# Retimed DeltaNet side chains: gate sums, key/query convolutions, block inverse copies and value waits

A Trainium2 kernel in Tile, reviewed for correctness before it was run.

## The reference

~~~python
import jax, jax.numpy as jnp
from jax import lax
import numpy as np
D_MODEL = 1024
BATCH = 1
SEQ = 256
DEPTH = 2
CHUNK = 64
N_MIXERS = 2
D_FF = 256 * ((8 * D_MODEL // 3 + 255) // 256)
RMS_EPS = 1e-6
L2_EPS = 1e-6
SC_WIDTH = 3
GDN_HEAD_DIM = 128
GDN_K_HEADS = D_MODEL // 128
GDN_V_HEADS = 2 * GDN_K_HEADS
GDN_KEY_DIM = GDN_K_HEADS * GDN_HEAD_DIM
GDN_VAL_DIM = GDN_V_HEADS * GDN_HEAD_DIM
GDN_CONV_WIDTH = 4
GDN_CONV_DIM = 2 * GDN_KEY_DIM + GDN_VAL_DIM
GDN_IN_DIM = GDN_CONV_DIM + GDN_VAL_DIM + 2 * GDN_V_HEADS
N_SC_LAYERS = (DEPTH + 1) // 2
N_GDN_LAYERS = DEPTH // 2
N_NORMS = 6
kernel_name = "hybrid_shortconv_gdn_macaron_trunk"
def rms_norm(x, g):
    xf = x.astype(jnp.float32)
    y = xf * lax.rsqrt(jnp.mean(xf * xf, axis=-1, keepdims=True) + RMS_EPS)
    return (y * g.astype(jnp.float32)).astype(x.dtype)
def causal_depthwise_conv(x, w):
    k, c = w.shape
    return lax.conv_general_dilated(
        x, w[:, None, :].astype(x.dtype), window_strides=(1,), padding=[(k - 1, 0)],
        dimension_numbers=("NWC", "WIO", "NWC"), feature_group_count=c)
def swiglu(x, w_gate_up, w_down):
    gate, up = jnp.split(x @ w_gate_up, 2, axis=-1)
    return (jax.nn.silu(gate) * up) @ w_down
def short_conv_mixer(x, w_in, conv_w, w_out):
    b, c, v = jnp.split(x @ w_in, 3, axis=-1)
    y = b * causal_depthwise_conv(c * v, conv_w)
    return y @ w_out
def l2norm(x):
    return x * lax.rsqrt(jnp.sum(x * x, axis=-1, keepdims=True) + L2_EPS)
def chunk_gated_delta_rule(q, k, v, g, beta):
    bsz, nh, t, dk = q.shape
    dv = v.shape[-1]
    n = t // CHUNK
    q = q * (dk ** -0.5)
    def rs(a):
        return a.reshape(bsz, nh, n, CHUNK, *a.shape[3:])
    q, k, v, g, beta = rs(q), rs(k), rs(v), rs(g), rs(beta)
    g = jnp.cumsum(g, axis=-1)
    k_beta = k * beta[..., None]
    v_beta = v * beta[..., None]
    idx = jnp.arange(CHUNK)
    causal = idx[:, None] >= idx[None, :]
    strict = idx[:, None] > idx[None, :]
    decay = jnp.exp(jnp.where(causal, g[..., :, None] - g[..., None, :], -jnp.inf))
    a = jnp.where(strict, jnp.einsum("bhncd,bhnsd->bhncs", k_beta, k) * decay, 0.0)
    eye = jnp.eye(CHUNK, dtype=q.dtype)
    t_inv = lax.linalg.triangular_solve(eye + a, jnp.broadcast_to(eye, a.shape),
                                        left_side=True, lower=True)
    u = jnp.einsum("bhncs,bhnse->bhnce", t_inv, v_beta)
    w = jnp.einsum("bhncs,bhnsd->bhncd", t_inv, k_beta * jnp.exp(g)[..., None])
    qk = jnp.where(causal, jnp.einsum("bhncd,bhnsd->bhncs", q, k) * decay, 0.0)
    q_g = q * jnp.exp(g)[..., None]
    g_last = g[..., -1]
    k_tail = k * jnp.exp(g_last[..., None] - g)[..., None]
    def step(state, inp):
        q_g_n, qk_n, u_n, w_n, k_tail_n, gl_n = inp
        v_new = u_n - jnp.einsum("bhcd,bhde->bhce", w_n, state)
        o = jnp.einsum("bhcd,bhde->bhce", q_g_n, state) + jnp.einsum("bhcs,bhse->bhce", qk_n, v_new)
        state = state * jnp.exp(gl_n)[..., None, None] + jnp.einsum("bhcd,bhce->bhde", k_tail_n, v_new)
        return state, o
    xs = tuple(jnp.moveaxis(a_, 2, 0) for a_ in (q_g, qk, u, w, k_tail, g_last))
    s0 = jnp.zeros((bsz, nh, dk, dv), dtype=q.dtype)
    _, o = lax.scan(step, s0, xs)
    return jnp.moveaxis(o, 0, 2).reshape(bsz, nh, t, dv)
def gated_deltanet_mixer(x, w_in, conv_w, a_log, dt_bias, norm_w, w_out):
    bsz, t, _ = x.shape
    proj = x @ w_in
    qkv, z, b, a = jnp.split(proj, [GDN_CONV_DIM, GDN_CONV_DIM + GDN_VAL_DIM,
                                    GDN_CONV_DIM + GDN_VAL_DIM + GDN_V_HEADS], axis=-1)
    qkv = jax.nn.silu(causal_depthwise_conv(qkv, conv_w))
    q, k, v = jnp.split(qkv.astype(jnp.float32), [GDN_KEY_DIM, 2 * GDN_KEY_DIM], axis=-1)
    rep = GDN_V_HEADS // GDN_K_HEADS
    q = jnp.repeat(l2norm(q.reshape(bsz, t, GDN_K_HEADS, GDN_HEAD_DIM)), rep, axis=2)
    k = jnp.repeat(l2norm(k.reshape(bsz, t, GDN_K_HEADS, GDN_HEAD_DIM)), rep, axis=2)
    v = v.reshape(bsz, t, GDN_V_HEADS, GDN_HEAD_DIM)
    beta = jax.nn.sigmoid(b.astype(jnp.float32))
    g = -jnp.exp(a_log.astype(jnp.float32)) * jax.nn.softplus(
        a.astype(jnp.float32) + dt_bias.astype(jnp.float32))
    o = chunk_gated_delta_rule(q.transpose(0, 2, 1, 3), k.transpose(0, 2, 1, 3),
                               v.transpose(0, 2, 1, 3), g.transpose(0, 2, 1),
                               beta.transpose(0, 2, 1))
    o = o.transpose(0, 2, 1, 3)
    o = o * lax.rsqrt(jnp.mean(o * o, axis=-1, keepdims=True) + RMS_EPS) * norm_w.astype(jnp.float32)
    o = o * jax.nn.silu(z.astype(jnp.float32).reshape(bsz, t, GDN_V_HEADS, GDN_HEAD_DIM))
    return o.reshape(bsz, t, GDN_VAL_DIM).astype(x.dtype) @ w_out
def setup_inputs(seed: int = 0) -> dict:
    key = jax.random.key(seed)
    ks = jax.random.split(key, 16)
    f32 = jnp.float32
    d = D_MODEL
    x = jax.random.normal(ks[0], (BATCH, SEQ, d), f32)
    norm_g = 1.0 + 0.02 * jax.random.normal(ks[1], (DEPTH, N_NORMS, d), f32)
    ffn_w_gate_up = jax.random.normal(ks[2], (DEPTH, 2, d, 2 * D_FF), f32) * d ** -0.5
    ffn_w_down = jax.random.normal(ks[3], (DEPTH, 2, D_FF, d), f32) * D_FF ** -0.5
    sc_w_in = jax.random.normal(ks[4], (N_SC_LAYERS, d, 3 * d), f32) * d ** -0.5
    sc_conv_w = jax.random.normal(ks[5], (N_SC_LAYERS, SC_WIDTH, d), f32) * SC_WIDTH ** -0.5
    sc_w_out = jax.random.normal(ks[6], (N_SC_LAYERS, d, d), f32) * d ** -0.5
    gdn_w_in = jax.random.normal(ks[7], (N_GDN_LAYERS, d, GDN_IN_DIM), f32) * d ** -0.5
    gdn_conv_w = jax.random.normal(ks[8], (N_GDN_LAYERS, GDN_CONV_WIDTH, GDN_CONV_DIM), f32) * GDN_CONV_WIDTH ** -0.5
    gdn_a_log = jnp.log(jax.random.uniform(ks[9], (N_GDN_LAYERS, GDN_V_HEADS), f32, 1.0, 16.0))
    gdn_dt_bias = 1.0 + 0.1 * jax.random.normal(ks[10], (N_GDN_LAYERS, GDN_V_HEADS), f32)
    gdn_norm_w = 1.0 + 0.02 * jax.random.normal(ks[11], (N_GDN_LAYERS, GDN_HEAD_DIM), f32)
    gdn_w_out = jax.random.normal(ks[12], (N_GDN_LAYERS, GDN_VAL_DIM, d), f32) * GDN_VAL_DIM ** -0.5
    return {"x": x, "norm_g": norm_g, "ffn_w_gate_up": ffn_w_gate_up, "ffn_w_down": ffn_w_down,
            "sc_w_in": sc_w_in, "sc_conv_w": sc_conv_w, "sc_w_out": sc_w_out,
            "gdn_w_in": gdn_w_in, "gdn_conv_w": gdn_conv_w, "gdn_a_log": gdn_a_log,
            "gdn_dt_bias": gdn_dt_bias, "gdn_norm_w": gdn_norm_w, "gdn_w_out": gdn_w_out}
def reference(x, norm_g, ffn_w_gate_up, ffn_w_down, sc_w_in, sc_conv_w, sc_w_out,
              gdn_w_in, gdn_conv_w, gdn_a_log, gdn_dt_bias, gdn_norm_w, gdn_w_out):
    h = x
    for i in range(DEPTH):
        g = norm_g[i]
        ff = swiglu(rms_norm(h, g[0]), ffn_w_gate_up[i, 0], ffn_w_down[i, 0])
        h = h + 0.5 * rms_norm(ff, g[1])
        m_in = rms_norm(h, g[2])
        j = i // N_MIXERS
        if i % N_MIXERS == 0:
            mix = short_conv_mixer(m_in, sc_w_in[j], sc_conv_w[j], sc_w_out[j])
        else:
            mix = gated_deltanet_mixer(m_in, gdn_w_in[j], gdn_conv_w[j], gdn_a_log[j],
                                       gdn_dt_bias[j], gdn_norm_w[j], gdn_w_out[j])
        h = h + rms_norm(mix, g[3])
        ff = swiglu(rms_norm(h, g[4]), ffn_w_gate_up[i, 1], ffn_w_down[i, 1])
        h = h + 0.5 * rms_norm(ff, g[5])
    return h
_drawn_inputs = setup_inputs
def setup_inputs(seed=0):
    import zlib
    import numpy as np
    out = dict(_drawn_inputs(seed))
    spreads = {}
    factors = {'gdn_dt_bias': 57.936, 'gdn_norm_w': 25.236, 'gdn_a_log': 8.0}
    for name, (base, spread) in spreads.items():
        noise = np.random.default_rng([zlib.crc32(name.encode()), seed]).standard_normal(out[name].shape)
        drawn = base * np.exp(spread * noise) if base else spread * noise
        out[name] = __import__('jax').numpy.asarray(drawn.astype(out[name].dtype))
    for name, factor in factors.items():
        out[name] = (out[name] * factor).astype(out[name].dtype)
    return out
~~~

## The kernel before

This version passed the check below.

Parts that the change does not touch are left out, as marked.

~~~python
from contextlib import ExitStack, nullcontext
import concourse.bass as bass
import concourse.tile as tile
from concourse import mybir
from concourse._compat import with_exitstack
F32 = mybir.dt.float32
F32R = mybir.dt.float32r
AF = mybir.ActivationFunctionType
ALU = mybir.AluOpType
PSUM = bass.MemoryType.PSUM
P = 128
T = 256
NT = 2
D = 1024
KD = D // P
DFF = 2816
NSLAB = DFF // 256
NVH = 16
NG = 4
B32 = 32
EPS = 1e-6
LAG = 6
SPLIT = 1024
HEAD = 2
NW = 8
NRAW = 3
NSMALL = 22
NBIG = 8
NROW = 3
KQ_WAIT = 3
INV_WAIT = 37
V_WAIT = 4
SCAN_WAIT = 2
ORD = "00111222"
GORD = "00012222"
GSPLIT = 1024
TPOS = 1
DEFER = 4
ZW1 = 3
ZW2 = 2
SC0 = 3
WARM = 10
GUACT = 1
@with_exitstack
def trunk_kernel(ctx: ExitStack, tc: tile.TileContext, x, norm_g, w_gu, w_dn, sc_in, sc_cw, sc_out,
                 gdn_h0, gdn_h1, gdn_a0, gdn_a1, gdn_a2, gdn_v, gdn_z, gdn_cw, gdn_al, gdn_dt, gdn_nw, gdn_out, eye, upper, slower, out, stop=None):
    nc = tc.nc
    V, S, G, PE = nc.vector, nc.scalar, nc.gpsimd, nc.tensor
    const = ctx.enter_context(tc.tile_pool(name="const", bufs=1))
    wp = ctx.enter_context(tc.tile_pool(name="wp", bufs=NW))
    rp = ctx.enter_context(tc.tile_pool(name="rp", bufs=NRAW))
    hp = ctx.enter_context(tc.tile_pool(name="hp", bufs=NSMALL))
    bp = ctx.enter_context(tc.tile_pool(name="bp", bufs=NBIG))
    sp = ctx.enter_context(tc.tile_pool(name="sp", bufs=2))
    ps_acc = ctx.enter_context(tc.tile_pool(name="ps_acc", bufs=4, space=PSUM))
    ps = ctx.enter_context(tc.tile_pool(name="ps", bufs=4, space=PSUM))
    h = [const.tile([P, D], F32, name=f"h{t}") for t in range(NT)]
    ident = const.tile([P, P], F32, name="ident")
    g_in = sp.tile([P, D], F32, name="gamma", tag="row", bufs=NROW)
    nc.scalar.dma_start(g_in[0:1, :], norm_g[0, 0].unsqueeze(0))
    nc.scalar.dma_start(ident, eye)
    for t in range(NT):
        for r in (slice(0, 512), slice(512, D)):
            nc.sync.dma_start(h[t][:, r], x[t][:, r])
    tri_u = const.tile([P, P], F32, name="tri_u")
    tri_s = const.tile([P, P], F32, name="tri_s")
    mhalf = const.tile([P, 8], F32, name="mhalf")
    G.memset(mhalf, -0.5)
    phalf = const.tile([P, 4], F32, name="phalf")
    G.memset(phalf, 0.5)
    ones = sp.tile([P, T], F32, name="hf")
    G.memset(ones[0:1, 0:P], 1.0)
    def gamma_row(layer, j):
        g = row("gamma")
        with tc.issue_after(loads[16]):
            nc.sync.dma_start(g, norm_g[layer, j].partition_broadcast(P))
        return g
    class Ticker:
        def __init__(self):
            self.now, self.chains = 0, []
        def start(self, gen, delay=0):
            self.chains.append([self.now + delay, gen])
        def tick(self):
            self.now += 1
# ... lines 85 to 91 left out
    def unit(src, split=SPLIT, after=None, spare=False):
        n = src.shape[-1]
        raw = big([P, n], F32, "raw") if spare else rp.tile([P, n], F32, name="raw")
        loads.append(nc.sync.dma_start(raw, src).ins)
        hi = wp.tile([P, n], F32R, name="whi")
        lo = wp.tile([P, n], F32R, name="wlo")
        for c in range(0, n, split):
            r = slice(c, min(n, c + split))
            with tc.issue_after(after[0]) if after else nullcontext():
                S.activation(hi[:, r], raw[:, r], AF.Copy)
# ... lines 102 to 104 left out
    def row(name):
        return sp.tile([P, D], F32, name=name, tag="row", bufs=NROW)
    def slab(shape, dtype, name):
        return hp.tile(shape, dtype, name=name, tag="slab")
    def big(shape, dtype, name):
        return bp.tile(shape, dtype, name=name, tag="big")
    marks, newest, loads = {}, [None], []
    def load_slab(src, width=SPLIT, order=None, spare=0):
        us = []
        for q in range(src.shape[0]):
            us.append(unit(src[q], width, marks[0][int(order[q])] if order else None, q < spare))
        return us
    def rstd_of(parts, each=None):
        n = len(parts)
        ss = sp.tile([P, 3], F32, name="ss", bufs=4)
        for i, src in enumerate(parts):
            junk = sp.tile([P, 512], mybir.dt.bfloat16, name="junk", bufs=1)
            sq = S.activation(junk[:, 0:src.shape[-1]], src, AF.Square, scale=1.0 / 32.0, accum_out=ss[:, i:i + 1])
            if each is not None:
                each(i)
        if n == 3:
            G.tensor_scalar(ss[:, 1:2], ss[:, 0:1], ss[:, 1:2], None, ALU.add)
        r = sp.tile([P, 1], F32, name="rstd", bufs=4)
        G.tensor_scalar(r, ss[:, n - 1:n], ss[:, n - 2:n - 1], EPS, ALU.add, ALU.add)
        G.tensor_tensor(r, r, mhalf[:, 0:1], ALU.pow)
        return r, sq.ins
    HALVES = (slice(0, 512), slice(512, D))
    def halves(ap):
        return [ap[:, r] for r in HALVES]
    def pre_norm(t, xh, xl, g, rs=None, after=None):
# ... lines 135 to 140 left out
        def turn(after=None):
            for b, o in enumerate(halves(xs)):
                pt = ps.tile([P, 4, P], F32, name="mm")
# ... lines 144 to 151 left out
    def post_norm(t, acc, g, dst=None):
# ... lines 153 to 162 left out
        for r in HALVES:
            st = V.scalar_tensor_tensor(h[t][:, r], u[:, r], rstd, h[t][:, r], ALU.mult, ALU.add).ins
            if dst is not None:
                nc.sync.dma_start(dst[:, r], h[t][:, r])
        return sq, st
    both = []
    def new_xT():
        x2 = sp.tile([P, KD, 2, NT, P], F32R, name="x2", bufs=1)
        both.append(x2)
        return x2[:, :, 0].rearrange("p k t q -> p t k q"), x2[:, :, 1].rearrange("p k t q -> p t k q")
    def act_group(pt, w, t, xh, xl, defer=0, ks=None):
        per = KD // len(w)
        width = w[0][0].shape[-1] // per
        def part(k):
            c = slice((k % per) * width, (k % per + 1) * width)
            return w[k // per][0][:, c], w[k // per][1][:, c]
        for k in ks or range(KD + defer):
# ... lines 180 to 188 left out
    def head_slabs(ws, xh, xl, evac, mid, defer=DEFER):
        late = None
        for t in range(NT):
            if t == 1:
                mid()
            for i, w in enumerate(ws):
                n = w[0][0].shape[-1] * len(w) // KD
                pt = ps.tile([P, n], F32, name="mm")
# ... lines 197 to 201 left out
    def first_slab(src, xh, xl, evac):
# ... lines 203 to 208 left out
        pts = [ps.tile([P, 512], F32, name="mm") for _ in range(NT)]
# ... lines 210 to 236 left out
    def wide_group(w, col):
        pt = ps.tile([P, 2, T], F32, name="mm")
# ... lines 239 to 252 left out
    def total(pt, dst):
        c = sp.tile([P, T], F32, name="corr")
        S.activation(c, pt[:, 1, :], AF.Copy)
        V.tensor_tensor(dst, pt[:, 0, :], c, ALU.add)
    def out_proj(srcs, yh, yl, finish, last, lag=LAG):
        n = len(srcs)
        acc = [[(ps_acc.tile([P, 512], F32, name="acc"), r) for r in HALVES] for _ in range(NT)]
        if last:
            b = ps.tile([P, 512], F32, name="mm")
            acc[1][1:] = [(acc[1][1][0][:, 0:256], slice(512, 768)), (b[:, 0:256], slice(768, D))]
        ws = {}
        def step(t, c, parts=None):
# ... lines 265 to 291 left out
    def ffn_proj(layer, ab, xh, xl, mid, head=HEAD):
# ... lines 293 to 304 left out
        def evac_head(t, s, pt):
            sg = sp.tile([P, 256], F32, name="sg")
            S.activation(sg, pt[:, 0:256], AF.Silu)
            hf = sp.tile([P, 256], F32, name="hf")
            V.tensor_tensor(hf, sg, pt[:, 256:512], ALU.mult)
            def late():
                tp = ps.tile([P, 2, P], F32, name="mm")
# ... lines 312 to 321 left out
        for s in range(head, NSLAB):
# ... lines 323 to 326 left out
            for j in range(2):
# ... lines 328 to 332 left out
                sg = sp.tile([P, T], F32, name="sg")
                total(pg, sg)
                S.activation(sg, sg, AF.Silu)
                hf = sp.tile([P, T], F32, name="hf")
# ... lines 337 to 343 left out
    def sc_proj(xh, xl, mid):
        hh, hl, cv = [], [], []
        cw = const.tile([P, KD, 3], F32, name="cw")
# ... lines 347 to 349 left out
        def evac_head(t, s, pt):
            sg = sp.tile([P, 256], F32, name="sg")
            S.activation(sg, pt[:, 0:256], AF.Copy)
            hf = sp.tile([P, 256], F32, name="hf")
            V.tensor_tensor(hf, sg, pt[:, 256:512], ALU.mult)
            def late():
                tp = ps.tile([P, 2, P], F32, name="mm")
# ... lines 357 to 362 left out
        def conv(s):
            yc = slab([P, 2, T], F32, "yc")
            for j in range(2):
                ch = 2 * s + j
                V.tensor_scalar(yc[:, j, :], cv[s][:, j, :], cw[:, ch, 2:3], None, ALU.mult)
                for k in (1, 2):
                    V.scalar_tensor_tensor(yc[:, j, k:], cv[s][:, j, 0:T - k], cw[:, ch, 2 - k:3 - k],
                                           yc[:, j, k:], ALU.mult, ALU.add)
            y.append(yc)
        for s in range(4):
            if s >= HEAD:
                w = load_slab(sc_in[s])
                for j in range(2):
                    pc = wide_group(w, j * P)
                    pv = wide_group(w, 256 + j * P)
                    sg = sp.tile([P, T], F32, name="sg")
                    total(pc, sg)
                    hf = sp.tile([P, T], F32, name="hf")
# ... lines 381 to 388 left out
        for s in range(2):
            w = load_slab(sc_in[4 + s])
            for i in range(2):
# ... lines 392 to 395 left out
                hf = sp.tile([P, 2, T], F32, name="yb")
                for j in range(2):
                    total(wide_group(w, (2 * i + j) * P), hf[:, j, :])
                V.tensor_tensor(hf, y[2 * s + i], hf, ALU.mult)
                S.activation(a, hf, AF.Copy)
                V.tensor_tensor(b, hf, a, ALU.subtract)
        return slab_view(hh), slab_view(hl)
    def gdn_proj(xh, xl, mid):
        nc.sync.dma_start(tri_u, upper)
        nc.sync.dma_start(tri_s, slower)
        cw = const.tile([P, 32, 4], F32, name="gcw")
        nc.sync.dma_start(cw, gdn_cw)
        nw = const.tile([P, 1], F32, name="gnw")
        nc.sync.dma_start(nw, gdn_nw)
        al = const.tile([P, NVH], F32, name="al")
        nc.sync.dma_start(al, gdn_al.partition_broadcast(P))
        dtb = const.tile([P, NVH], F32, name="dtb")
        nc.sync.dma_start(dtb, gdn_dt.partition_broadcast(P))
        def small(name, n=2 * NVH):
            return const.tile([P, n], F32, name=name)
        ba = small("ba", 4 * NVH).rearrange("p (t n) -> p t n", t=NT)
        beta = small("beta").rearrange("p (t n) -> p t n", t=NT)
        g = small("glog").rearrange("p (t n) -> p t n", t=NT)
        dec = [[None] * NG for _ in range(NT)]
        etail = small("etail", NVH)
        eg = small("eg", NVH)
        def bc(ap, n):
            return ap.unsqueeze(1).broadcast_to([P, n, ap.shape[-1]])
        def side_bank():
            return (ps if tail[0] else ps_acc).tile([P, 4, P], F32, name="mm" if tail[0] else "acc")
        tail = [False]
        def gates():
            def sm(name):
                return sp.tile([P, NT, NVH], F32, name=name, bufs=1)
            a, u, e, z, q = sm("ga"), sm("gb"), sm("gc"), sm("gd"), sm("ge")
            G.tensor_tensor(a, ba[:, :, NVH:], bc(dtb, NT), ALU.add)
            G.tensor_scalar(u, a, 0.0, -2.0, ALU.max, ALU.mult)
            G.tensor_tensor(e, a, u, ALU.add)
            first = S.activation(e, e, AF.Exp).ins
            with tc.issue_after(first):
                S.activation(al, al, AF.Exp)
            S.activation(beta, ba[:, :, 0:NVH], AF.Exp, scale=-1.0)
            V.tensor_scalar(z, e, 2.0, None, ALU.add)
            V.reciprocal(z, z)
            V.tensor_tensor(z, z, e, ALU.mult)
            V.tensor_tensor(u, z, z, ALU.mult)
            V.tensor_scalar(q, u, 1.0 / 19.0, None, ALU.mult)
            for k in (17, 15, 13, 11, 9, 7, 5, 3):
                V.scalar_tensor_tensor(q, q, 1.0 / k, u, ALU.add, ALU.mult)
            V.scalar_tensor_tensor(q, q, 1.0, z, ALU.add, ALU.mult)
            V.tensor_scalar(a, a, 0.0, None, ALU.max)
            V.scalar_tensor_tensor(q, q, 2.0, a, ALU.mult, ALU.add)
            V.scalar_tensor_tensor(g, q, -1.0, bc(al, NT), ALU.mult, ALU.mult)
            G.tensor_scalar(beta, beta, 1.0, None, ALU.add)
            V.reciprocal(beta, beta)
            pg = side_bank().rearrange("p a b -> p (a b)")[:, 0:2 * NVH].rearrange("p (t n) -> p t n", t=NT)
            PE.matmul(pg[:, 0, :], lhsT=tri_s, rhs=g[:, 0, :], start=True, stop=True)
            PE.matmul(pg[:, 1, :], lhsT=tri_u, rhs=g[:, 1, :], start=True, stop=True)
            S.activation(etail, pg[:, 0, :], AF.Exp)
            S.activation(eg, pg[:, 1, :], AF.Exp)
        def decays():
            gus = []
            for gi in range(NG):
                gu = big([P, NT, 4, P], F32, "gu")
                for t in range(NT):
                    if 2 * gi + t < GUACT:
                        for hv in range(4):
                            S.activation(gu[:, t, hv, :], tri_u, AF.Copy, scale=g[:, t, 4 * gi + hv:4 * gi + hv + 1])
                        continue
                    V.tensor_tensor(gu[:, t], bc(tri_u, 4),
                                    g[:, t, 4 * gi:4 * gi + 4].unsqueeze(2).broadcast_to([P, 4, P]), ALU.mult)
                gus.append(gu)
            while not convs:
                yield 1
            for gi in range(NG):
                for t in range(NT):
                    pd = side_bank()
                    PE.matmul(pd, lhsT=tri_s, rhs=gus[gi][:, t], start=True, stop=True)
                    d = slab([P, 4, P], F32, "dec")
                    last_exp[0] = S.activation(d, pd, AF.Exp).ins
                    G.affine_select(d, d, pattern=[[0, 4], [1, P]], compare_op=ALU.is_ge, fill=0.0, base=0,
                                    channel_multiplier=-1)
                    dec[t][gi] = d
                if gi % 2:
                    yield 1
            dec_done[0] = True
            while convs:
                kq_silu(*convs.pop(0))
        dec_done, convs = [False], []
        last_exp = [None]
        def silu(o, i):
            with tc.issue_after(last_exp[0]):
                S.activation(o, i, AF.Silu)
        kq = [None] * KD
        kq1 = [None] * KD
        ktok = const.tile([P, KD, P], F32, name="ktok")
        KQ = [[None] * NT for _ in range(NG)]
        Dsc, nk, eq, wt = [None] * NG, [None] * NG, [None] * NG, [None] * NG
        Ld = row("blk").rearrange("p (a b) -> p a b", a=B32)
        def conv(dst, src, ch):
            S.activation(dst, src, AF.Copy, scale=cw[:, ch, 3:4])
            for j in (1, 2, 3):
                V.scalar_tensor_tensor(dst[:, j:], src[:, 0:T - j], cw[:, ch, 3 - j:4 - j],
                                       dst[:, j:], ALU.mult, ALU.add)
        raws, kq_time = {}, [0] * KD
        def kq_raw(kh, c, src):
            if kh not in raws:
                raws[kh] = slab([P, 2, T], F32, "kq")
            conv(raws[kh][:, c, :], src, c * KD + kh)
            if c == 1:
                if dec_done[0]:
                    kq_silu(kh, raws[kh])
                else:
                    convs.append((kh, raws[kh]))
        def kq_silu(kh, t_):
            silu(t_, t_)
            kq[kh], kq_time[kh] = t_, tk.now
        def kq_chain():
            for gi in range(NG):
                ss = sp.tile([P, NT, 2, 2], F32, name="kss", bufs=2)
                k1 = slab([P, 2, 2, P], F32, "kq1")
                pkq = []
                for i in range(2):
                    kh = 2 * gi + i
                    while kq[kh] is None or tk.now < kq_time[kh] + KQ_WAIT:
                        yield 1
                    tp = side_bank().rearrange("p (t c) d -> p t c d", t=NT)
                    for t in range(NT):
                        for c in range(2):
                            PE.transpose(tp[:, t, c, :], kq[kh][:, c, t * P:(t + 1) * P], ident)
                    pk = side_bank().rearrange("p (t c) d -> p t c d", t=NT)
                    for t in range(NT):
                        PE.matmul(pk[:, t, :, :], lhsT=kq[kh][:, 0, t * P:(t + 1) * P],
                                  rhs=kq[kh][:, :, t * P:(t + 1) * P], start=True, stop=True)
                    pkq.append(pk)
                    S.activation(ktok[:, kh, :], tp[:, 0, 0, :], AF.Copy)
                    S.activation(k1[:, i, :, :], kq[kh][:, :, P:], AF.Copy)
                    kq1[kh] = k1[:, i, :, :]
                    for t in range(NT):
                        for c in range(2):
                            junk = sp.tile([P, 512], mybir.dt.bfloat16, name="junk", bufs=1)
                            S.activation(junk[:, 0:P], tp[:, t, c, :], AF.Square, accum_out=ss[:, t, c, i:i + 1])
                    yield 1
                while dec[1][gi] is None:
                    yield 1
                G.tensor_scalar(ss, ss, EPS, None, ALU.add)
                rk = sp.tile([P, NT, 2], F32, name="rk", bufs=2)
                V.reciprocal(rk, ss[:, :, 0, :])
                dd = small(f"dsc{gi}", 8).rearrange("p (t n) -> p t n", t=NT)
                for t in range(NT):
                    G.tensor_tensor(dd[:, t, :].rearrange("p (k v) -> p k v", k=2),
                                    beta[:, t, 4 * gi:4 * gi + 4].rearrange("p (k v) -> p k v", k=2),
                                    rk[:, t, :].unsqueeze(2).broadcast_to([P, 2, 2]), ALU.mult)
                for t in range(NT):
                    m = big([P, 4, 2, P], F32, "KQ")
                    for hv in range(4):
                        V.scalar_tensor_tensor(m[:, hv, :, :], pkq[hv // 2][:, t, :, :], dd[:, t, hv:hv + 1],
                                               bc(dec[t][gi][:, hv, :], 2), ALU.mult, ALU.mult)
                    KQ[gi][t] = m
                    for b in range(4):
                        r = slice(b * B32, (b + 1) * B32)
                        o = Ld[r, :, 8 * gi + t:8 * gi + t + 7:2].rearrange("p i v -> p v i")
                        i_ = m[r, :, 0, b * B32:(b + 1) * B32]
                        S.activation(o, i_, AF.Copy)
                n = small(f"nk{gi}", 4).rearrange("p (t n) -> p t n", t=NT)
                G.tensor_tensor(n, ss[:, :, 0, :], phalf.rearrange("p (t n) -> p t n", t=NT), ALU.pow)
                q = small(f"eq{gi}", 4).rearrange("p (t n) -> p t n", t=NT)
                G.tensor_scalar(q, ss[:, :, 1, :], 128.0 * EPS, None, ALU.mult)
                w = small(f"wt{gi}", 4)
                G.tensor_tensor(w, etail[:, 4 * gi:4 * gi + 4], dd[:, 0, :], ALU.mult)
                Dsc[gi], nk[gi], eq[gi], wt[gi] = dd, n, q, w
                yield 1
            tk.start(invert())
        inv_done = [False] * NG
        def invert():
            LL = row("blk").rearrange("p (a b) -> p a b", a=B32)
            V.transpose(LL, Ld)
            X = row("blk").rearrange("p (a b) -> p a b", a=B32)
            G.memset(X, 0.0)
            G.memset(X.rearrange("p i c -> p (i c)")[:, 0:B32 * B32:B32 + 1], 1.0)
            for j in range(B32 - 1):
                n, m = B32 - 1 - j, j + 1
                tmp = sp.tile([P, 256], F32, name="sg")
                tv = tmp[:, 0:n * m].rearrange("p (i c) -> p i c", i=n)
                V.tensor_tensor(tv, LL[:, j + 1:, j:j + 1].broadcast_to([P, n, m]),
                                X[:, j:j + 1, 0:m].broadcast_to([P, n, m]), ALU.mult)
                V.tensor_tensor(X[:, j + 1:, 0:m], X[:, j + 1:, 0:m], tv, ALU.subtract)
            Xd = row("blk").rearrange("p (a b) -> p a b", a=B32)
            V.transpose(Xd.rearrange("p h c -> p c h"), X.rearrange("p i c -> p c i"))
            Yd = row("blk").rearrange("p (a b) -> p a b", a=B32)
            V.transpose(Yd.rearrange("p h i -> p i h"), X)
            T1 = row("blk").rearrange("p (a b) -> p a b", a=B32)
            for gi in range(NG):
                for t in range(NT):
                    for b in range(4):
                        r = slice(b * B32, (b + 1) * B32)
                        G.tensor_copy(KQ[gi][t][r, :, 0, r], Yd[r, 8 * gi + t:8 * gi + t + 7:2, :])
            yield INV_WAIT
            for half in range(2):
                hs = slice(16 * half, 16 * half + 16)
                gis = (2 * half, 2 * half + 1)
                E = {}
                for gi in gis:
                    E[gi] = slab([P, 8, 64], F32, "E64")
                    for b in range(2):
                        r = slice(b * B32, (b + 1) * B32)
                        G.tensor_copy(E[gi][r, :, r], Xd[r, 8 * gi:8 * gi + 8, :])
                    G.memset(E[gi][0:B32, :, B32:], 0.0)
                pt = side_bank().rearrange("p a (b c) -> p (a b) c", c=B32)
                for x in range(16):
                    ht = 16 * half + x
                    m = KQ[ht // 8][ht % 2]
                    for b in (0, 2):
                        r0, r1 = slice(b * B32, (b + 1) * B32), slice((b + 1) * B32, (b + 2) * B32)
                        PE.matmul(pt[r1, x, :], lhsT=m[r0, (ht // 2) % 4, 0, r1], rhs=Xd[r0, ht, :],
                                  start=True, stop=True)
                for b in (1, 3):
                    r = slice(b * B32, (b + 1) * B32)
                    S.activation(T1[r, hs, :], pt[r], AF.Copy)
                yield 1
                py = side_bank().rearrange("p a (b c) -> p (a b) c", c=B32)
                for x in range(16):
                    ht = 16 * half + x
                    for b in (0, 2):
                        r0, r1 = slice(b * B32, (b + 1) * B32), slice((b + 1) * B32, (b + 2) * B32)
                        PE.matmul(py[r0, x, :], lhsT=T1[r1, ht, :], rhs=Yd[r1, ht, :], start=True, stop=True)
                    PE.matmul(py[B32:64, x, :], lhsT=Yd[B32:64, ht, :], rhs=T1[B32:64, ht, :], start=True, stop=True)
                for gi in gis:
                    x0 = 8 * (gi % 2)
                    S.activation(E[gi][B32:64, :, 0:B32], py[B32:64, x0:x0 + 8, :], AF.Copy, scale=-1.0)
                    for t in range(NT):
                        for b in (0, 2):
                            r0, r1 = slice(b * B32, (b + 1) * B32), slice((b + 1) * B32, (b + 2) * B32)
                            S.activation(KQ[gi][t][r0, :, 0, r1], py[r0, x0 + t:x0 + t + 7:2, :], AF.Copy, scale=-1.0)
                yield 1
                lo, up = slice(0, 64), slice(64, P)
                for gi in gis:
                    pz = side_bank().rearrange("p a (b c) -> p (a b) c", c=64)
                    for x in range(8):
                        PE.matmul(pz[up, x, :], lhsT=KQ[gi][x % 2][lo, x // 2, 0, up], rhs=E[gi][lo, x, :],
                                  start=True, stop=True)
                    S.activation(E[gi][up], pz[up], AF.Copy)
                yield 1
                for gi in gis:
                    pw = side_bank().rearrange("p a (b c) -> p (a b) c", c=64)
                    for x in range(8):
                        PE.matmul(pw[lo, x, :], lhsT=E[gi][up, x, :], rhs=KQ[gi][x % 2][up, x // 2, 0, up],
                                  start=True, stop=True)
                    for t in range(NT):
                        S.activation(KQ[gi][t][lo, :, 0, up], pw[lo, t:t + 7:2, :], AF.Copy, scale=-1.0)
                    inv_done[gi] = True
        nv = [None] * NG
        def v_pair(gi, i, pt, tiles):
            vc = sp.tile([P, 2, T], F32, name="yb")
            for j in range(2):
                conv(vc[:, j, :], pt[:, j, :], 16 + 4 * gi + 2 * i + j)
            silu(vc, vc)
            yield V_WAIT
            tp = ps.tile([P, NT, 2, P], F32, name="mm")
            for t in range(NT):
                for j in range(2):
                    PE.transpose(tp[:, t, j, :], vc[:, j, t * P:(t + 1) * P], ident)
            for t in range(NT):
                S.activation(tiles[t][:, 2 * i:2 * i + 2, :], tp[:, t, :, :], AF.Copy,
                             scale=nk[gi][:, t, i:i + 1])
            if i == 1:
                nv[gi] = tiles
        oS = [[None] * NG for _ in range(NT)]
        osc = [[None] * NG for _ in range(NT)]
        def solve(gi, t, r):
            pu = side_bank()
            for hv in range(4):
                PE.matmul(pu[:, hv, :], lhsT=KQ[gi][t][:, hv, 0, :], rhs=r[:, hv, :], start=True, stop=True)
            y = slab([P, 4, P], F32, "ysol")
            S.activation(y, pu, AF.Copy)
            yield SCAN_WAIT
            return y
        def intra(gi, t, y):
            po = side_bank()
            for hv in range(4):
                PE.matmul(po[:, hv, :], lhsT=KQ[gi][t][:, hv, 1, :], rhs=y[:, hv, :],
                          start=True, stop=True)
            return po
        def out_scale(gi, t, o):
            ss = sp.tile([P, 4], F32, name="oss", bufs=2)
            for hv in range(4):
                junk = sp.tile([P, 512], mybir.dt.bfloat16, name="junk", bufs=1)
                S.activation(junk[:, 0:P], o[:, hv, :], AF.Square, accum_out=ss[:, hv:hv + 1])
            r = small(f"osc{gi}_{t}", 4)
            G.tensor_scalar(ss, ss, 1.0 / 128.0, None, ALU.mult)
            G.tensor_tensor(r.rearrange("p (k v) -> p k v", k=2), ss.rearrange("p (k v) -> p k v", k=2),
                            eq[gi][:, t, :].unsqueeze(2).broadcast_to([P, 2, 2]), ALU.add)
            G.tensor_tensor(r, r, mhalf[:, 0:4], ALU.pow)
            osc[t][gi] = r
            oS[t][gi] = o
        def scan(gi):
            while nv[gi] is None or not inv_done[gi]:
                yield 1
            yield SC0
            y = yield from solve(gi, 0, nv[gi][0])
            yw = row("yw")[:, 0:4 * P].rearrange("p (a b) -> p a b", a=4)
            for hv in range(4):
                V.tensor_scalar(yw[:, hv, :], y[:, hv, :], wt[gi][:, hv:hv + 1], None, ALU.mult)
            po = intra(gi, 0, y)
            o = slab([P, 4, P], F32, "oS")
            S.activation(o, po, AF.Copy)
            yield SCAN_WAIT
            pS = side_bank()
            for i in range(2):
                PE.matmul(pS[:, 2 * i:2 * i + 2, :], lhsT=ktok[:, 2 * gi + i, :], rhs=yw[:, 2 * i:2 * i + 2, :],
# ... lines 706 to 708 left out
            out_scale(gi, 0, o)
            yield SCAN_WAIT
            pp, pq = side_bank(), side_bank()
            for c, dst in ((0, pp), (1, pq)):
# ... lines 713 to 717 left out
            for hv in range(4):
                c = slice(4 * gi + hv, 4 * gi + hv + 1)
                V.scalar_tensor_tensor(r[:, hv, :], pp[:, hv, :], eg[:, c], nv[gi][1][:, hv, :],
                                       ALU.mult, ALU.subtract)
            for hv in range(4):
                c = slice(4 * gi + hv, 4 * gi + hv + 1)
                S.activation(o[:, hv, :], pq[:, hv, :], AF.Copy, scale=eg[:, c])
            yield SCAN_WAIT
            y = yield from solve(gi, 1, r)
            po = intra(gi, 1, y)
            V.tensor_tensor(o, o, po, ALU.subtract)
            out_scale(gi, 1, o)
        hh = [[None] * NG for _ in range(NT)]
        hl = [[None] * NG for _ in range(NT)]
        def z_chain(gi, t, zs):
            while osc[t][gi] is None:
                yield 1
            yield ZW1
            for hv in range(4):
                V.scalar_tensor_tensor(zs[:, hv, :], oS[t][gi][:, hv, :], osc[t][gi][:, hv:hv + 1], zs[:, hv, :],
                                       ALU.mult, ALU.mult)
            yield ZW2
            tp = ps.tile([P, 4, P], F32, name="mm")
            for hv in range(4):
                PE.transpose(tp[:, hv, :], zs[:, hv, :], ident)
            ab = big([P, 2, 4, P], F32R, "hb")
            a, b = ab[:, 0], ab[:, 1]
            S.activation(a, tp, AF.Copy, scale=nw)
            V.scalar_tensor_tensor(b, tp, nw, a, ALU.mult, ALU.subtract)
            hh[t][gi], hl[t][gi] = a, b
        def z_group(gi):
            w = load_slab(gdn_z[gi])
            for t in range(NT):
                pt = ps.tile([P, 512], F32, name="mm")
                act_group(pt, w, t, xh, xl)
                zs = slab([P, 4, P], F32, "zs")
                silu(zs, pt.rearrange("p (h d) -> p h d", h=4))
                tk.start(z_chain(gi, t, zs))
        craw = [slab([P, 2, T], F32, "craw") for _ in range(4)]
        order = [(kh, c) for kh in range(KD) for c in range(2)]
        heads = [order[0:3], order[3:7]]
        def evac_head(t, s, pt):
            n = len(heads[s])
            if s == 0:
                S.activation(ba[:, t, :], pt[:, 0:2 * NVH], AF.Copy)
                pt = pt[:, 2 * NVH:]
                if t == 1:
                    gates()
                    tk.start(decays())
            tok = sp.tile([P, 4, P], F32, name="yb")
            S.activation(tok[:, 0:n, :], pt.rearrange("p (h d) -> p h d", h=n), AF.Copy)
            def late():
                tp = ps.tile([P, 4, P], F32, name="mm")
                for i in range(n):
                    PE.transpose(tp[:, i, :], tok[:, i, :], ident)
                for i, (kh, c) in enumerate(heads[s]):
                    S.activation(craw[kh][:, c, t * P:(t + 1) * P], tp[:, i, :], AF.Copy)
            return late
        def head_tail(late):
            yield 1
            late()
            for kh, c in order[0:7]:
                kq_raw(kh, c, craw[kh][:, c, :])
        tk.start(head_tail(head_slabs([load_slab(gdn_h0, GSPLIT, GORD), load_slab(gdn_h1, GSPLIT, GORD[4:])], xh, xl, evac_head, mid, 0)))
        tk.start(kq_chain())
        pt = None
        for src, tiles in ((gdn_a0, order[7:11]), (gdn_a1, order[11:15]), (gdn_a2, order[15:16])):
            w = load_slab(src)
            for i, (kh, c) in enumerate(tiles):
                if i % 2 == 0:
                    pt = ps.tile([P, 2, T], F32, name="mm")
                stat_group(pt[:, i % 2, :], w, i * P, xh, xl)
                kq_raw(kh, c, pt[:, i % 2, :])
        def v_group(gi):
            w = load_slab(gdn_v[gi])
            tiles = [slab([P, 4, P], F32, "nv") for _ in range(NT)]
            tk.start(scan(gi))
            for i in range(2):
                pt = ps.tile([P, 2, T], F32, name="mm")
                for j in range(2):
                    stat_group(pt[:, j, :], w, (2 * i + j) * P, xh, xl)
                tk.start(v_pair(gi, i, pt, tiles))
        for gi in range(NG - 1):
            z_group(gi)
        for gi in range(NG):
            v_group(gi)
        z_group(NG - 1)
        tail[0] = True
        def view(hs):
            def get(c, t):
                while hs[t][c // 4] is None:
                    tk.tick()
                return hs[t][c // 4][:, c % 4, :]
            return get
        return view(hh), view(hl)
    seq = []
    for layer in range(2):
        seq += [(layer, 0, 'ffn', 0), (layer, 2, 'mix', None), (layer, 4, 'ffn', 1)]
    seq = seq[:stop]
    xT = new_xT()
    warm = sp.tile([P, 512], mybir.dt.bfloat16, name="hf")
    G.memset(warm, 0.0)
    g0 = [ps_acc.tile([P, 512], F32, name="acc") for _ in range(2)]
    pw = ps_acc.tile([P, 512], F32, name="acc")
    for i in range(WARM):
        PE.matmul(pw, lhsT=warm[:, 0:P], rhs=warm, start=True, stop=True)
        if i == 3:
            for pg, r in zip(g0, (slice(0, 512), slice(512, D))):
                PE.matmul(pg, lhsT=ones[0:1, 0:P], rhs=g_in[0:1, r], start=True, stop=True)
    mid = None
    for i, (layer, jn, kind, ab) in enumerate(seq):
        last = i == len(seq) - 1
        xh, xl = xT
        if kind == 'ffn':
# ... lines 832 to 897 left out
def kernel(**inputs):
# ... lines 899 to 902 left out
    args = [nc.dram_tensor(f"in_{n}", a.shape, mybir.dt.from_np(a.dtype), kind="ExternalInput").ap()
            for n, a in arrays.items()]
    args.append(nc.dram_tensor("out", (NT, P, D), F32, kind="ExternalOutput").ap())
# ... lines 906 to 910 left out
~~~

## The change

The change re-paces the generator chains that run beside the DeltaNet projection matmuls, so that the tensor engine meets side work only when its operands are ready. The gate prefix sums move next to the decay matmuls, and the last three head convolutions are held back so the decay exponentials go first. The diagonal-block copies into `KQ` follow the more urgent `E64` copies, half by half. Short operations on the `ss`/`dd` path move from GpSimd to the vector engine, and the wait constants are adjusted to suit.

~~~diff
--- before.py
+++ after.py
@@ -26,11 +26,13 @@
 NRAW = 3
 NSMALL = 22
 NBIG = 8
 NROW = 3
-KQ_WAIT = 3
+KQ_WAIT = 5
+PAIR_WAIT = 3
 INV_WAIT = 37
-V_WAIT = 4
+V_WAIT = (9, 6, 4, 4)
+CONV_WAIT = 3
 SCAN_WAIT = 2
 ORD = "00111222"
 GORD = "00012222"
 GSPLIT = 1024
@@ -447,8 +449,9 @@
             V.scalar_tensor_tensor(q, q, 2.0, a, ALU.mult, ALU.add)
             V.scalar_tensor_tensor(g, q, -1.0, bc(al, NT), ALU.mult, ALU.mult)
             G.tensor_scalar(beta, beta, 1.0, None, ALU.add)
             V.reciprocal(beta, beta)
+        def gate_sums():
             pg = side_bank().rearrange("p a b -> p (a b)")[:, 0:2 * NVH].rearrange("p (t n) -> p t n", t=NT)
             PE.matmul(pg[:, 0, :], lhsT=tri_s, rhs=g[:, 0, :], start=True, stop=True)
             PE.matmul(pg[:, 1, :], lhsT=tri_u, rhs=g[:, 1, :], start=True, stop=True)
             S.activation(etail, pg[:, 0, :], AF.Exp)
@@ -466,8 +469,9 @@
                                     g[:, t, 4 * gi:4 * gi + 4].unsqueeze(2).broadcast_to([P, 4, P]), ALU.mult)
                 gus.append(gu)
             while not convs:
                 yield 1
+            gate_sums()
             for gi in range(NG):
                 for t in range(NT):
                     pd = side_bank()
                     PE.matmul(pd, lhsT=tri_s, rhs=gus[gi][:, t], start=True, stop=True)
@@ -537,14 +541,14 @@
                             S.activation(junk[:, 0:P], tp[:, t, c, :], AF.Square, accum_out=ss[:, t, c, i:i + 1])
                     yield 1
                 while dec[1][gi] is None:
                     yield 1
-                G.tensor_scalar(ss, ss, EPS, None, ALU.add)
+                V.tensor_scalar(ss, ss, EPS, None, ALU.add)
                 rk = sp.tile([P, NT, 2], F32, name="rk", bufs=2)
                 V.reciprocal(rk, ss[:, :, 0, :])
                 dd = small(f"dsc{gi}", 8).rearrange("p (t n) -> p t n", t=NT)
                 for t in range(NT):
-                    G.tensor_tensor(dd[:, t, :].rearrange("p (k v) -> p k v", k=2),
+                    V.tensor_tensor(dd[:, t, :].rearrange("p (k v) -> p k v", k=2),
                                     beta[:, t, 4 * gi:4 * gi + 4].rearrange("p (k v) -> p k v", k=2),
                                     rk[:, t, :].unsqueeze(2).broadcast_to([P, 2, 2]), ALU.mult)
                 for t in range(NT):
                     m = big([P, 4, 2, P], F32, "KQ")
@@ -563,9 +567,9 @@
                 G.tensor_scalar(q, ss[:, :, 1, :], 128.0 * EPS, None, ALU.mult)
                 w = small(f"wt{gi}", 4)
                 G.tensor_tensor(w, etail[:, 4 * gi:4 * gi + 4], dd[:, 0, :], ALU.mult)
                 Dsc[gi], nk[gi], eq[gi], wt[gi] = dd, n, q, w
-                yield 1
+                yield PAIR_WAIT
             tk.start(invert())
         inv_done = [False] * NG
         def invert():
             LL = row("blk").rearrange("p (a b) -> p a b", a=B32)
@@ -584,13 +588,8 @@
             V.transpose(Xd.rearrange("p h c -> p c h"), X.rearrange("p i c -> p c i"))
             Yd = row("blk").rearrange("p (a b) -> p a b", a=B32)
             V.transpose(Yd.rearrange("p h i -> p i h"), X)
             T1 = row("blk").rearrange("p (a b) -> p a b", a=B32)
-            for gi in range(NG):
-                for t in range(NT):
-                    for b in range(4):
-                        r = slice(b * B32, (b + 1) * B32)
-                        G.tensor_copy(KQ[gi][t][r, :, 0, r], Yd[r, 8 * gi + t:8 * gi + t + 7:2, :])
             yield INV_WAIT
             for half in range(2):
                 hs = slice(16 * half, 16 * half + 16)
                 gis = (2 * half, 2 * half + 1)
@@ -600,8 +599,13 @@
                     for b in range(2):
                         r = slice(b * B32, (b + 1) * B32)
                         G.tensor_copy(E[gi][r, :, r], Xd[r, 8 * gi:8 * gi + 8, :])
                     G.memset(E[gi][0:B32, :, B32:], 0.0)
+                for gi in gis:
+                    for t in range(NT):
+                        for b in range(4):
+                            r = slice(b * B32, (b + 1) * B32)
+                            G.tensor_copy(KQ[gi][t][r, :, 0, r], Yd[r, 8 * gi + t:8 * gi + t + 7:2, :])
                 pt = side_bank().rearrange("p a (b c) -> p (a b) c", c=B32)
                 for x in range(16):
                     ht = 16 * half + x
                     m = KQ[ht // 8][ht % 2]
@@ -649,9 +653,9 @@
             vc = sp.tile([P, 2, T], F32, name="yb")
             for j in range(2):
                 conv(vc[:, j, :], pt[:, j, :], 16 + 4 * gi + 2 * i + j)
             silu(vc, vc)
-            yield V_WAIT
+            yield V_WAIT[gi]
             tp = ps.tile([P, NT, 2, P], F32, name="mm")
             for t in range(NT):
                 for j in range(2):
                     PE.transpose(tp[:, t, j, :], vc[:, j, t * P:(t + 1) * P], ident)
@@ -775,9 +779,11 @@
             return late
         def head_tail(late):
             yield 1
             late()
-            for kh, c in order[0:7]:
+            for i, (kh, c) in enumerate(order[0:7]):
+                if i == 4:
+                    yield CONV_WAIT
                 kq_raw(kh, c, craw[kh][:, c, :])
         tk.start(head_tail(head_slabs([load_slab(gdn_h0, GSPLIT, GORD), load_slab(gdn_h1, GSPLIT, GORD[4:])], xh, xl, evac_head, mid, 0)))
         tk.start(kq_chain())
         pt = None
~~~

## The check

The check is the build for the chip, then a run in the instruction-level simulator with its race detector on. The run must end, and the outputs must be finite and agree with the reference within bounds. The ways it can end:

A. it passes
B. a data race: two accesses to the same memory (SBUF, PSUM or DRAM) that nothing orders, a PSUM bank conflict among them
C. a semaphore race: a wait that different increments can meet, or an increment or clear that is not ordered with a wait and can change what the wait sees
D. deadlock or hang: instructions wait on each other for ever, whether the build finds the cycle, the simulator stops, or the run times out
E. NaN or inf turns up in an output or on the way
F. wrong values: finite, but they differ from the reference by more than the check allows
G. a read of memory that was never written or still holds another tile's data, or an access out of bounds
H. the build refuses the kernel: no space, an operand or instruction that the hardware rules do not allow, or a check of the builder such as low-precision accumulation
I. the chip stops the program with an error

## The review, before the run

**Highest risk: `head_tail` against the first `gdn_a0` group.** `kq_raw(kh, c, src)` silently assumes that `c == 0` comes before `c == 1`. On `c == 1` it either calls `kq_silu` or queues `convs.append((kh, raws[kh]))`, and `silu(t_, t_)` then reads the whole `[P, 2, T]` slab.

For seven of the eight heads, one source delivers both halves in order. Head 3 is split. `order[6] = (3,0)` comes from `head_tail`. `order[7] = (3,1)` comes from the main loop, straight after the first `stat_group`.

Nothing but tick counts orders these two. Tile dependencies follow the traced order, so they cannot repair a wrong one.

Ticks counted from `tk.start(head_tail(...))`, with `decays` earlier in the chain list:
- Tick 1: `head_tail` stops at `yield 1`.
- Tick 2: `late()`, then convs (0,0), (0,1), (1,0), (1,1), then `yield CONV_WAIT` (3).
- Tick 3: `decays` sees `convs`, runs `gate_sums()` and groups 0 and 1.
- Tick 4: `decays` runs groups 2 and 3.
- Tick 5: `decays` sets `dec_done` and drains `convs`. Only after that does `head_tail` run (2,0), (2,1), (3,0).

The old code ran all seven convs at tick 2. The new code needs five ticks inside the first `stat_group`.

The body of `stat_group` is not shown, so its tick count must be inferred. At one column per cycle, three N=256 matmuls over eight k steps take about 2.6 µs.
- `V_WAIT = 4` was tuned to cover two four-tap convolutions and a SiLU, about 3 µs.
- `SCAN_WAIT = 2` covers one 512-wide PSUM evacuation plus latency.
- `INV_WAIT = 37` covers 62 dependent vector operations plus transposes.

All three suggest roughly 0.64 µs per tick, which is a tick every second k, or four per group.

With four ticks, `kq_raw(3, 1, ...)` runs between ticks 4 and 5. It allocates `raws[3]`, writes only `[:, 1, :]`, and appends to `convs`. Tick 5 then applies `silu` to `raws[3]` while `[:, 0, :]` has never been written, in a slab slot used by earlier layers. The (3,0) convolution lands afterwards. With eight ticks per group the order survives.

**Gate sums.** `gate_sums` is a sibling of `gates` and uses only enclosing names. It is called once, before any `dec` is set. `etail` is first read after `dec[1][gi]` exists, and `eg` later still. Safe.

**`KQ` diagonal copies.** Half 0 touches only groups 0 and 1, and half 1 only groups 2 and 3. The first matmuls of a half read off-diagonal blocks. `pw`, which needs `KQ[up, 0, up]`, is traced after the copies. `Yd` was already live through both halves for `py`, so the three `row` slots behave as before. Safe.

**GpSimd to vector moves.** `ss` and `dd` are fp32 SBUF tiles with the same shapes and the same broadcast. Tracked dependencies order them against the scalar accumulators and the later GpSimd `pow`. Safe.

**Slab slots.** Eight `dec`, eight `kq` and four `kq1` slabs make 20 of 22, with `craw` released after the head convs. The later `invert` start does not crowd `nv`, `zs` and `E64`. No cycle found.

**`yb`, two slots, with `V_WAIT[0] = 9`.** The third `vc` takes a slot only after an earlier `vc` has been released, which depends on all of its accessors, the transposes after the wait included. Safe.

**PSUM.** `pg` takes one `acc` bank ahead of the `pd` banks and is evacuated by two Exp activations. `tp`/`pk` for two heads need four banks, as before. No new concurrent accumulation groups.

**`PAIR_WAIT`, `KQ_WAIT`.** These only delay consumers; the `None` polls still guard them. `nk[gi]` is set long before `v_pair` needs it.

The place that deserves the least trust is `yield CONV_WAIT` inside `head_tail`, because of head 3.

Chances: A 0.37, B 0.01, C 0.01, D 0.04, E 0.04, F 0.05, G 0.46, H 0.01, I 0.01.

Forecast: G.

## The result

The version read memory that it had not written, or went out of bounds.

~~~text
RuntimeError: Attempt to read data for sbuf tensor kq_6579 (id: 1212) accessed memory that's potentially conflicting with
  - yc_2168 (line 110, id: 399)
~~~

## The repair

A later version passed the same check. Against the failing version:

~~~diff
--- before.py
+++ after.py
@@ -495,24 +495,25 @@
         ktok = const.tile([P, KD, P], F32, name="ktok")
         KQ = [[None] * NT for _ in range(NG)]
         Dsc, nk, eq, wt = [None] * NG, [None] * NG, [None] * NG, [None] * NG
         Ld = row("blk").rearrange("p (a b) -> p a b", a=B32)
         def conv(dst, src, ch):
             S.activation(dst, src, AF.Copy, scale=cw[:, ch, 3:4])
             for j in (1, 2, 3):
                 V.scalar_tensor_tensor(dst[:, j:], src[:, 0:T - j], cw[:, ch, 3 - j:4 - j],
                                        dst[:, j:], ALU.mult, ALU.add)
-        raws, kq_time = {}, [0] * KD
+        raws, kq_time, parts = {}, [0] * KD, [0] * KD
         def kq_raw(kh, c, src):
             if kh not in raws:
                 raws[kh] = slab([P, 2, T], F32, "kq")
             conv(raws[kh][:, c, :], src, c * KD + kh)
-            if c == 1:
+            parts[kh] += 1
+            if parts[kh] == 2:
                 if dec_done[0]:
                     kq_silu(kh, raws[kh])
                 else:
                     convs.append((kh, raws[kh]))
         def kq_silu(kh, t_):
             silu(t_, t_)
             kq[kh], kq_time[kh] = t_, tk.now
         def kq_chain():
             for gi in range(NG):
~~~

## Which parts matter

Each of these was run through the same check:

- only the part of the repair at lines 504 to 504 (from `raws, kq_time = {}, [0] * KD`) of the failing version: read memory that it had not written, or went out of bounds, as before

## Why

`kq_raw` used the index of a half as proof that the slab was complete. On `if c == 1:` it either calls `kq_silu` or queues `convs.append((kh, raws[kh]))`, and `silu(t_, t_)` then reads the whole `[P, 2, T]` slab. That holds only if the call for `c == 0` has already been made for the same head.

`order` lists (0,0), (0,1), (1,0) and so on. `head_tail` handles `order[0:7]`, which ends at (3,0). The main loop handles `order[7:11]`, `order[11:15]` and `order[15:16]`, which start at (3,1). Heads 0 to 2 get both halves inside `head_tail`, and heads 4 to 7 get both from the main loop, each in order. Head 3 is the only one split between two streams, and only the tick count orders those streams.

Before the change, `head_tail` ran all seven convolutions in the step after its `yield 1`. The change inserts `yield CONV_WAIT` at `i == 4`. This holds (2,0), (2,1) and (3,0) back three more ticks, to tick 5 counted from the start of `head_tail`. The main loop reaches `kq_raw(3, 1, ...)` right after its first `stat_group`.

The failing order is then as follows:
1. The main loop calls `kq_raw(3, 1, ...)`. It creates `raws[3]` and writes only `[:, 1, :]`.
2. Because `c == 1`, the slab is queued in `convs`, or activated at once if `dec_done` is already set.
3. `decays`, which was started inside `head_slabs` and so before `head_tail`, drains `convs` in the queued case. Either way `silu(t_, t_)` reads both halves.
4. The convolution for (3,0) is traced afterwards.

Tile takes dependencies from the traced order, so it cannot move the later write ahead of the read.

`slab` gives every such tile the tag "slab", and `yc` comes from the same helper in the short-convolution layer. The slot behind `[:, 0, :]` therefore still held `yc` bytes. That is the message: `kq_6579` read memory potentially conflicting with `yc_2168`. `conv` cannot be the reader. Its `S.activation` writes a whole half before the `scalar_tensor_tensor` calls read that half back.

The repair counts halves. `parts[kh] += 1` and `if parts[kh] == 2:` make the SiLU follow whichever half arrives second. For head 3 that is now (3,0) from `head_tail`. Once `dec_done` is set, the SiLU is issued there directly; otherwise the complete slab is queued.

Both convolutions then precede the read in traced order, whatever the tick rate. This is a cure of the order and does not hide the read. `CONV_WAIT` and every other retiming stay in the repaired version, so none of them had to be undone.

The part run alone, at line 504, only creates `parts` and changes no decision. It failed as before. The increment and the new condition are what decide, with line 504 needed to define the counter. Those two lines without line 504 were not run.

Some points stay open. The message does not name the head; that it is head 3 follows from the code. The body of `stat_group` and part of `Ticker` are left out, so the exact number of ticks is unknown. The failing version without `yield CONV_WAIT` was not run. Because the old version passed and this yield is what delays (3,0), it is very probably the trigger.

## On a chip

It would do harm on a chip, most likely as wrong values with no error. The SiLU would act on leftover `yc` data, and the late (3,0) convolution would then overwrite that half without any SiLU, because `c == 0` never triggered one. This rests on the code; no chip run is shown.

## The review in hindsight

The review was right, in letter and in cause. The deciding step was to ask what `c == 1` in `kq_raw` takes for granted, and then to list which stream delivers each half: "Head 3 is split. `order[6] = (3,0)` comes from `head_tail`. `order[7] = (3,1)` comes from the main loop". It also saw that traced order, and so Tile's dependencies, could not rescue a wrong tick order, and that the slab slot had been used by earlier layers.

The weak step is "All three suggest roughly 0.64 µs per tick, which is a tick every second k, or four per group." Nothing shown says that the wait constants measure a tick. The result fits the conclusion that (3,1) came first, but it does not establish four ticks per group. The firmer argument needed no rate, though by itself it shows a risk and not a certain failure: the order was guarded by nothing except a count, and the change moved that count from tick 2 to tick 5.

## What to carry to other kernels

When a change inserts a yield into one of several interleaved generator chains, list every object that two chains fill jointly and check what decides that it is complete. A test such as "this is the last index" is an ordering assumption; a count of the parts whose writes have been traced does not depend on which comes last, as long as each part comes exactly once and the dependencies of the consumer are still tracked from the traced order. Automatic dependency tracking follows traced order, so it cannot repair a consumer that is traced before its producer.
